# A change to a kernel

A Trainium2 kernel in Tile. Each change is traced through the code before it is run; then its result is given, and at the end why.

## The inputs

From the reference program:

~~~python
D_MODEL = 1024
BATCH = 1
SEQ = 1024
DEPTH = 1
D_MIX = 1024
POOL_WINDOWS = (2, 4, 8, 16)
POOL_WIDTH = 512
POOL_GROUP = POOL_WIDTH // len(POOL_WINDOWS)
N_HEADS = 8
N_KV_HEADS = 2
HEAD_DIM = 64
ATTN_WIDTH = N_HEADS * HEAD_DIM
KV_WIDTH = N_KV_HEADS * HEAD_DIM
N_IDX_HEADS = 8
IDX_DIM = 64
TOPK_MAX = 256
ROPE_THETA = 10000.0
Q_BLOCK = 128
EPS = 1e-6
SPLITS = (POOL_WIDTH, POOL_WIDTH, ATTN_WIDTH, KV_WIDTH, KV_WIDTH, ATTN_WIDTH,
          N_IDX_HEADS * IDX_DIM, IDX_DIM, N_IDX_HEADS)
D_IN_PROJ = 2888
kernel_name = "hybrid_pool_dsa_parallel_heads"
_drawn_inputs = setup_inputs
def setup_inputs(seed: int = 0) -> dict:
    key = jax.random.key(seed)
    ks = jax.random.split(key, 12)
    f32 = jnp.float32
    x = jax.random.normal(ks[0], (BATCH, SEQ, D_MODEL), f32)
    c = jax.random.normal(ks[1], (BATCH, D_MODEL), f32)
    norm_w = 1.0 + 0.1 * jax.random.normal(ks[2], (DEPTH, D_MODEL), f32)
    w_ada = jax.random.normal(ks[3], (DEPTH, D_MODEL, 3 * D_MODEL), f32) * D_MODEL ** -0.5
    b_ada = 0.01 * jax.random.normal(ks[4], (DEPTH, 3 * D_MODEL), f32)
    w_in = jax.random.normal(ks[5], (DEPTH, D_MODEL, D_IN_PROJ), f32) * D_MODEL ** -0.5
    q_norm_w = 1.0 + 0.1 * jax.random.normal(ks[6], (DEPTH, HEAD_DIM), f32)
    k_norm_w = 1.0 + 0.1 * jax.random.normal(ks[7], (DEPTH, HEAD_DIM), f32)
    w_pool = jax.random.normal(ks[8], (DEPTH, len(POOL_WINDOWS), POOL_GROUP, POOL_GROUP), f32) * POOL_GROUP ** -0.5
    pool_scale = 1.0 + 0.1 * jax.random.normal(ks[9], (DEPTH, POOL_WIDTH), f32)
    w_out = jax.random.normal(ks[10], (DEPTH, D_MIX, D_MODEL), f32) * D_MIX ** -0.5
    return {"x": x, "c": c, "norm_w": norm_w, "w_ada": w_ada, "b_ada": b_ada,
            "w_in": w_in, "q_norm_w": q_norm_w, "k_norm_w": k_norm_w,
            "w_pool": w_pool, "pool_scale": pool_scale, "w_out": w_out}
def setup_inputs(seed=0):
    import zlib
    import numpy as np
    out = dict(_drawn_inputs(seed))
    spreads = {}
    factors = {'b_ada': 5.547, 'q_norm_w': 8.0, 'k_norm_w': 8.0}
    for name, (base, spread) in spreads.items():
        noise = np.random.default_rng([zlib.crc32(name.encode()), seed]).standard_normal(out[name].shape)
        drawn = base * np.exp(spread * noise) if base else spread * noise
        out[name] = __import__('jax').numpy.asarray(drawn.astype(out[name].dtype))
    for name, factor in factors.items():
        out[name] = (out[name] * factor).astype(out[name].dtype)
    return out
~~~

## The kernel

This version passes the check below.

~~~python
from contextlib import ExitStack
import concourse.bass as bass
import concourse.tile as tile
from concourse import mybir
from concourse._compat import with_exitstack
F32 = mybir.dt.float32
F32R = mybir.dt.float32r
BF16 = mybir.dt.bfloat16
U16 = mybir.dt.uint16
I32 = mybir.dt.int32
AF = mybir.ActivationFunctionType
OP = mybir.AluOpType
AX = mybir.AxisListType
PSUM = bass.MemoryType.PSUM
P = 128
S = 1024
NT = 8
NH = 8
TOPK = 256
EPS = 1e-6
NEG = -3.0e38
MASK_NEG = -1.0e30
KVW = 328
NBIG = 35
KEYS = 33 * P
WORDER = [0, 9, 10, 11, 12, 13, 14, 15, 16, 1, 2, 3, 4, 5, 6, 7, 8]
SEL_RATE = 0.8
PV_LAG = 2
FILL_RATE = 0.75
SWAP16 = [(i + 16) % 32 for i in range(32)]
@with_exitstack
def hybrid_layer(ctx, tc, xT, cT, nwT, badaT, wada, wq3, wet, wkv, qnw, knw, wpool,
                 pscale, wout, cosT, sinT, cosS, sinS, wcnt, ident_in, rowk, outT):
    nc = tc.nc
    V, A, G, PE = nc.vector, nc.scalar, nc.gpsimd, nc.tensor
    ctx.enter_context(tc.manual_schedule())
    cp = ctx.enter_context(tc.tile_pool(name="const", bufs=1))
    sp = ctx.enter_context(tc.tile_pool(name="small", bufs=2))
    rp = ctx.enter_context(tc.tile_pool(name="ring", bufs=2))
    bp = ctx.enter_context(tc.tile_pool(name="big", bufs=NBIG))
    dp = ctx.enter_context(tc.tile_pool(name="spill", bufs=1, space=bass.MemoryType.DRAM))
    p1 = ctx.enter_context(tc.tile_pool(name="ps1", bufs=4, space=PSUM))
    p2 = ctx.enter_context(tc.tile_pool(name="ps2", bufs=2, space=PSUM))
    cnt = [0]
    def nm(s):
        cnt[0] += 1
        return f"{s}_{cnt[0]}"
    def big(dt=F32, w=1024, s="b"):
        return bp.tile([P, w], dt, tag="b", name=nm(s))
    def ring(tag, shape, dt, bufs, pool=None):
        return (pool or rp).tile(shape, dt, tag=tag, name=nm(tag), bufs=bufs)
    def load(src, w=1024):
        t = ring("ld", [P, w], F32, 2)
        nc.sync.dma_start(t, src)
        return t
    def stage(w=512, parts=P):
        return ring("st", [parts, w], F32, 3)
    def small(s, w, dt=F32, bufs=2):
        return sp.tile([P, w], dt, tag=s, name=nm(s), bufs=bufs)
    def bank(w=512):
        return p1.tile([P, w], F32, tag="m", name=nm("m"))
    def pair():
        return p2.tile([P, 1024], F32, tag="s", name=nm("s"))
    def const(shape, dt, src=None, s="c"):
        t = cp.tile(shape, dt, name=nm(s))
        if src is not None:
            nc.sync.dma_start(t, src)
        return t
    def mm(out, lhsT, rhs, start, stop):
        PE.matmul(out, lhsT, rhs, start=start, stop=stop)
    def split_pool(src, hi, lo):
        G.tensor_scalar(hi, src, 1.0, 1.0, op0=OP.mult, op1=OP.mult)
        G.tensor_tensor(lo, src, hi.bitcast(F32), op=OP.subtract)
    def split_act(src, hi, lo):
        A.copy(hi, src)
        V.tensor_tensor(lo, src, hi.bitcast(F32), op=OP.subtract)
    class Streams:
        def __init__(self):
            self.items = []
        def add(self, gen, rate=1.0):
            self.items.append([gen, rate, 0.0])
        def tick(self):
            for it in list(self.items):
                it[2] += it[1]
                while it[2] >= 1.0:
                    it[2] -= 1.0
                    if next(it[0], self) is self:
                        self.items.remove(it)
                        break
        def drain(self):
            while self.items:
                for it in self.items:
                    it[2] = 1.0 - it[1]
                self.tick()
    side = Streams()
    def run(main):
        for _ in main:
            side.tick()
    def seq(*gens):
        for g in gens:
            yield from g
    def once(fn, *args):
        fn(*args)
        yield
    c_sb = const([P, 8], F32, cT)
    xt = []
    for j in range(NT):
        t = big(s="xt")
        nc.sync.dma_start(t, xT[j])
        xt.append(t)
        if j == 0:
            ident = const([P, P], F32, ident_in)
    nw_sb = const([P, 8], F32, nwT)
    bada_sb = const([P, 24], F32, badaT)
    ones = const([P, 1], F32)
    G.memset(ones, 1.0)
    eps_sb = const([P, 1], F32)
    G.memset(eps_sb, EPS)
    blk = const([P, 2], F32)
    G.memset(blk, 0.0)
    G.memset(blk[0:64, 0:1], 1.0)
    G.memset(blk[64:128, 1:2], 1.0)
    masks = {}
    for i in range(2):
        n = (i + 1) * P
        m = cp.tile([P, n], BF16, name=nm("mask"))
        G.memset(m, 0.0)
        G.affine_select(m[:, i * P:n], m[:, i * P:n], pattern=[[-1, P]], base=0, channel_multiplier=1,
                        compare_op=OP.is_ge, fill=MASK_NEG)
        masks[i] = m
    keys = const([P, KEYS], U16)
    def key(i):
        o = sum((q + 1) * P for q in range(2, i))
        return keys[:, o:o + (i + 1) * P]
    mod_sb = const([P, 24], F32)
    gs = const([P, 8], F32)
    scb = big(s="scb")
    rsb = big(s="rsb")
    def modulation(w, col):
        m = mod_sb[:, col:col + 1]
        V.scalar_tensor_tensor(w, w, 1.0, scb, op0=OP.mult, op1=OP.mult, accum_out=m)
        V.tensor_tensor(m, m, bada_sb[:, col:col + 1], op=OP.add)
    hhi, hlo = [], []
    whl, ada, q3 = {}, {}, {}
    def lead_loads(j):
        ada[j] = []
        for q in range(2):
            t = big(s="wa")
            nc.sync.dma_start(t, wada[2 * j + q])
            ada[j].append(t)
        if j % 2 == 0:
            q3[j // 2] = load(wq3[j // 2], 768)
    def lead_split(j):
        w = q3[j // 2][:, j % 2 * 384:(j % 2 + 1) * 384]
        whl[j] = (ring("wh", [P, 384], F32R, 3), ring("wl", [P, 384], F32R, 3))
        split_pool(w, *whl[j])
    def lead_mod(j):
        modulation(ada[j][0], 8 + j)
        V.scalar_tensor_tensor(gs[:, j:j + 1], mod_sb[:, 8 + j:9 + j], 1.0, nw_sb[:, j:j + 1],
                               op0=OP.add, op1=OP.mult)
        modulation(ada[j][1], j)
    def lead_hi(j, ps=None):
        xn = big(s="xn")
        hhi.append(big(F32R, s="hhi"))
        for c in ([slice(0, 512), slice(512, 1024)] if j == 0 else [slice(0, 1024)]):
            if ps is not None:
                V.tensor_tensor(xn[:, c], xt[j][:, c], ps[:, c], op=OP.mult)
            else:
                G.tensor_tensor(xn[:, c], xt[j][:, c], rsb[:, c], op=OP.mult)
            A.activation(xn[:, c], xn[:, c], AF.Identity, scale=gs[:, j:j + 1], bias=mod_sb[:, j:j + 1])
            A.copy(hhi[j][:, c], xn[:, c])
        return xn
    def lead_lo(j, xn):
        hlo.append(big(F32R, s="hlo"))
        V.tensor_tensor(hlo[j], xn, hhi[j].bitcast(F32), op=OP.subtract)
    acc3 = [pair(), pair()]
    acc3c = [bank(), bank()]
    def qcol(e, half):
        if e < 2:
            return acc3[e][:, half * 512:(half + 1) * 512]
        return acc3c[half]
    sc = const([P, 8], F32)
    A.activation(sc, c_sb, AF.Silu)
    warm = const([P, 1], F32)
    A.activation(warm, eps_sb, AF.Sqrt)
    ps_c = [bank(), bank()]
    for b in range(NT):
        PE.transpose(ps_c[b // 4][:, b % 4 * P:(b % 4 + 1) * P], sc[:, b:b + 1].to_broadcast([P, P]), ident)
    for b in range(2):
        V.tensor_copy(scb[:, b * 512:(b + 1) * 512], ps_c[b])
    acc = None
    for j in range(NT):
        sq = big(s="sq")
        A.activation(sq, xt[j], AF.Square)
        if acc is not None:
            V.tensor_tensor(acc, acc, sq, op=OP.add)
        else:
            acc = sq
    for j in range(3):
        lead_loads(j)
    lead_split(0)
    ps_r = bank(8)
    for b in range(NT):
        mm(ps_r[:, b:b + 1], acc[:, b * P:(b + 1) * P], ones, True, True)
    rs = const([P, 8], F32)
    lead_mod(0)
    A.activation(rs, ps_r, AF.Sqrt, scale=1.0 / 1024.0, bias=eps_sb)
    V.reciprocal(rs, rs)
    ps_b = pair()
    for b in range(NT):
        PE.transpose(ps_b[:, b * P:(b + 1) * P], rs[:, b:b + 1].to_broadcast([P, P]), ident)
    xn = lead_hi(0, ps_b)
    A.copy(rsb, ps_b)
    lead_split(1)
    lead_mod(1)
    wk, wkq = [], []
    def load_wk(t):
        n = len(range(3 * t, min(3 * t + 3, NT))) * KVW
        wkq.append((load(wkv[:, 3 * t * KVW:3 * t * KVW + n], n), n))
    def split_wk(t):
        w, n = wkq[t]
        hi, lo = big(F32R, n, "wkh"), big(F32R, n, "wkl")
        split_act(w, hi, lo)
        for q in range(n // KVW):
            wk.append((hi[:, q * KVW:(q + 1) * KVW], lo[:, q * KVW:(q + 1) * KVW]))
    for j in range(NT):
        nxt = None
        lead_lo(j, xn)
        if j + 1 < NT:
            nxt = lead_hi(j + 1)
        if j + 2 < NT:
            lead_split(j + 2)
            lead_mod(j + 2)
        if j + 3 < NT:
            lead_loads(j + 3)
        if 4 <= j < 7:
            load_wk(j - 4)
        if j >= 5:
            split_wk(j - 5)
        whi, wlo = whl[j]
        steps = [(whi, hhi[j], k, h) for k in range(1) for h in range(2)]
        order = [(k, h) for k in range(3) for h in range(2)]
        if j == 0:
            order = [(0, 0), (1, 0), (0, 1), (1, 1), (2, 0), (2, 1)]
        for k, half in order:
            wt, ht = ((whi, hhi[j]), (wlo, hhi[j]), (whi, hlo[j]))[k]
            for e in range(3):
                mm(qcol(e, half), wt[:, e * P:(e + 1) * P], ht[:, half * 512:(half + 1) * 512],
                   j == 0 and k == 0, j == NT - 1 and k == 2)
        xn = nxt
    tabs = {}
    for n, src in (("cos", cosT), ("sin", sinT)):
        tabs[n] = big(s=n)
        nc.sync.dma_start(tabs[n], src)
    cosS_sb = const([P, 8, 64], F32, cosS)
    sinS_sb = const([P, 8, 64], F32, sinS)
    rowk_sb = const([P, 18], F32, rowk)
    qnw_sb = const([P, 1], F32, qnw)
    knw_sb = const([P, 64], F32, knw)
    psc_sb = const([P, 4], F32, pscale)
    wcnt_sb = const([P, 4, 16], F32, wcnt)
    wp_sb = const([P, 4, P], F32, wpool)
    wt_load, wt_split = {}, {}
    def need_load(n):
        if n < 17 and n not in wt_load:
            wt_load[n] = load(wet[WORDER[n]])
    def need_split(c):
        n, kh = c // 2, c % 2
        if n < 17 and c not in wt_split:
            need_load(n)
            wt_split[c] = (ring("wh", [P, 512], F32R, 3), ring("wl", [P, 512], F32R, 3))
            split_pool(wt_load[n][:, kh * 512:(kh + 1) * 512], *wt_split[c])
    late = []
    def settle():
        while late:
            late.pop(0)()
    def etile(n, out_cb):
        ps = [bank(), bank()]
        for kh in range(2):
            need_split(2 * n + kh)
            need_load(n + 1)
            for half in range(2):
                if half == 1:
                    need_split(2 * n + kh + 1)
                for jj in range(4):
                    j = 4 * kh + jj
                    whi, wlo = wt_split[2 * n + kh]
                    for k, (wt, ht) in enumerate(((whi, hhi[j]), (wlo, hhi[j]), (whi, hlo[j]))):
                        mm(ps[half], wt[:, jj * P:(jj + 1) * P], ht[:, half * 512:(half + 1) * 512],
                           j == 0 and k == 0, j == NT - 1 and k == 2)
                settle()
                if kh == 1:
                    late.append(lambda half=half: out_cb(half, ps[half]))
                yield
    def rotate(x, n0, outs):
        xs = x[:, n0:]
        n = S - n0
        cos_sb, sin_sb = tabs["cos"][:, n0:], tabs["sin"][:, n0:]
        sw = big(w=n, s="sw")
        V.stream_shuffle(sw, xs, SWAP16)
        G.tensor_tensor(xs, xs, cos_sb, op=OP.mult)
        G.tensor_tensor(sw, sw, sin_sb, op=OP.mult)
        yield
        w = n // len(outs)
        for q, o in enumerate(outs):
            V.tensor_tensor(o, xs[:, q * w:(q + 1) * w], sw[:, q * w:(q + 1) * w], op=OP.add)
    def stack(x, ta, tb):
        A.copy(ta[0:64], x[0:64])
        A.copy(tb[64:128], x[64:128])
        V.tensor_tensor(ta[64:128], x[0:64], ta[0:64].bitcast(F32), op=OP.subtract)
        V.tensor_tensor(tb[0:64], x[64:128], tb[64:128].bitcast(F32), op=OP.subtract)
    def rope_rows(src, out):
        t2 = stage().rearrange("p (s d) -> p s d", s=8)
        s5 = src.rearrange("p s (a h i) -> p s a h i", a=2, h=2)
        t5 = t2.rearrange("p s (a h i) -> p s a h i", a=2, h=2)
        c5 = sinS_sb.rearrange("p s (a h i) -> p s a h i", a=2, h=2)
        for h in range(2):
            for aa in range(2):
                V.tensor_tensor(t5[:, :, aa, h, :], s5[:, :, aa, 1 - h, :], c5[:, :, aa, h, :], op=OP.mult)
        V.tensor_tensor(src, src, cosS_sb, op=OP.mult)
        for d in range(2):
            V.tensor_tensor(out[:, :, d, :], src, t2, op=OP.add)
    def dup_transpose(rows, hi, lo):
        ps = pair()
        for st in range(NT):
            PE.transpose(ps[:, st * P:(st + 1) * P], rows[:, st, :], ident)
        split_act(ps, hi, lo)
    vrow = big(s="vrow")
    krow = big(s="krow")
    kirow = stage()
    wi = const([P, 8, 8], F32)
    def key_value_rows():
        for st in range(NT):
            ps = bank(KVW)
            for j in range(NT):
                hi, lo = wk[j]
                for k, (ht, wt) in enumerate(((hhi[j], hi), (hlo[j], hi), (hhi[j], lo))):
                    mm(ps, ht[:, st * P:(st + 1) * P], wt, j == 0 and k == 0, j == NT - 1 and k == 2)
            def cb(st=st, ps=ps):
                A.copy(krow[:, st * P:(st + 1) * P], ps[:, 0:128])
                A.copy(vrow[:, st * P:(st + 1) * P], ps[:, 128:256])
                A.copy(kirow[:, st * 64:(st + 1) * 64], ps[:, 256:320])
                A.mul(wi[:, st, :], ps[:, 320:328], 0.125 * 8 ** -0.5)
            settle()
            late.append(cb)
            if st >= 5:
                need_load(0)
            if st == 6:
                need_split(0)
            yield
    qi = []
    def index_queries(x):
        yield from rotate(x, 256, [x[:, 256:]])
        yield
        ta, tb = big(F32R, S - 256, "qi"), big(F32R, S - 256, "qi")
        stack(x[:, 256:], ta, tb)
        qi.extend((ta, tb))
        yield
    qi_x = []
    for e in range(3):
        x = big(s="qix")
        if e < 2:
            A.copy(x, acc3[e])
        else:
            for half in range(2):
                A.copy(x[:, half * 512:(half + 1) * 512], qcol(e, half))
        qi_x.append(x)
    def gate_mods():
        for b in range(NT):
            modulation(load(wada[16 + b]), 16 + b)
            yield
    side.add(seq(*[index_queries(x) for x in qi_x]), 1.4)
    side.add(gate_mods(), 1.0)
    run(key_value_rows())
    settle()
    x3 = big(s="qix")
    ki_hi, ki_lo = big(F32R, s="kih"), big(F32R, s="kil")
    kid = ring("kt", [P, S], F32, 2).rearrange("p (s t d) -> p s t d", s=8, t=2)
    side.add(once(rope_rows, kirow.rearrange("p (s d) -> p s d", s=8), kid))
    run(etile(0, lambda half, ps: A.copy(x3[:, half * 512:(half + 1) * 512], ps)))
    side.drain()
    dup_transpose(kid.rearrange("p s t d -> p s (t d)"), ki_hi, ki_lo)
    ga_d = dp.tile([P, 4, S], F32, name="ga_d")
    mixp_d = dp.tile([P, 4, S], F32, name="mixp_d")
    def gates(e):
        def cb(half, ps):
            t = stage()
            A.activation(t, ps, AF.Silu)
            late.append(lambda: nc.sync.dma_start(ga_d[:, e, half * 512:(half + 1) * 512], t))
        return etile(1 + e, cb)
    side.add(index_queries(x3))
    run(gates(0))
    side.drain()
    score = {}
    s23 = big(w=896, s="score")
    score[2], score[3] = s23[:, 0:384], s23[:, 384:896]
    for i in range(4, NT):
        score[i] = big(w=(i + 1) * P, s="score")
    def index_scores():
        for i in (7, 6, 5, 4, 3, 2):
            n = (i + 1) * P
            for h in range(NH):
                ps = pair()
                qh = qi[h][:, i * P - 256:(i + 1) * P - 256]
                for c0 in range(0, n, 512):
                    c1 = min(n, c0 + 512)
                    mm(ps[:, c0:c1], qh, ki_hi[:, c0:c1], True, False)
                    mm(ps[:, c0:c1], qh, ki_lo[:, c0:c1], False, True)
                r = ring("kt", [P, S], F32, 2)
                A.activation(r[:, :n], ps[:, :n], AF.Relu)
                if h == 0:
                    V.tensor_scalar(score[i], r[:, :n], wi[:, i, 0:1], None, op0=OP.mult)
                else:
                    V.scalar_tensor_tensor(score[i], r[:, :n], wi[:, i, h:h + 1], score[i],
                                           op0=OP.mult, op1=OP.add)
                yield
            d = score[i][:, i * P:n]
            G.affine_select(d, d, pattern=[[-1, P]], base=0, channel_multiplier=1,
                            compare_op=OP.is_ge, fill=NEG)
    side.add(seq(gates(1), gates(2)), 1.0 / 6)
    run(index_scores())
    side.drain()
    tiles = list(range(2, NT))
    on_act = (6, 7)
    nt = len(tiles)
    def selection():
        W = [(i + 1) * P for i in tiles]
        c0, neg, sgn, kc = (small(s, nt, bufs=1) for s in ("c0", "neg", "sgn", "kc"))
        for q, i in enumerate(tiles):
            A.activation(ring("junk", [P, W[q]], BF16, 2), score[i], AF.Sign,
                         accum_out=c0[:, q:q + 1])
        yield
        V.tensor_tensor(neg, c0, rowk_sb[:, 0:nt], op=OP.is_lt)
        V.tensor_scalar(sgn, neg, -2.0, 1.0, op0=OP.mult, op1=OP.add)
        V.tensor_tensor(kc, neg, rowk_sb[:, nt:2 * nt], op=OP.mult)
        V.tensor_tensor(kc, kc, rowk_sb[:, 2 * nt:3 * nt], op=OP.add)
        def magnitude(q, i):
            m = ring("kt", [P, W[q]], F32, 2)
            A.activation(m, score[i], AF.Relu, scale=sgn[:, q:q + 1])
            return m.bitcast(U16)
        for q, i in enumerate(tiles):
            m = magnitude(q, i)
            V.tensor_copy(key(i), m[:, 1::2])
            yield
        def bisect(nbits, out):
            a0 = tiles.index(on_act[0])
            x = small("x", nt)
            V.memset(x[:, 0:a0], float(1 << (nbits - 1)))
            V.memset(x[:, a0:nt], float(1 << (nbits - 1)) - 0.5)
            for b in range(nbits - 1, -1, -1):
                c = small("c", nt)
                for q, i in enumerate(tiles):
                    if i in on_act:
                        A.activation(ring("ajunk", [P, W[q]], BF16, 1), key(i), AF.Sign,
                                     bias=x[:, q:q + 1], scale=-1.0, accum_out=c[:, q:q + 1])
                    else:
                        V.tensor_scalar(ring("junk", [P, W[q]], BF16, 2), key(i), x[:, q:q + 1], None,
                                        op0=OP.is_lt, op1=OP.add, accum_out=c[:, q:q + 1])
                yield
                a, y = small("a", nt), small("y", nt)
                V.tensor_tensor(a, c, kc, op=OP.is_le)
                V.scalar_tensor_tensor(y, a, float(1 << b), x, op0=OP.mult, op1=OP.add)
                if b:
                    x = small("x", nt)
                    V.tensor_scalar(x, y, -float(1 << (b - 1)), None, op0=OP.add)
                else:
                    V.tensor_scalar(out[:, 0:a0], y[:, 0:a0], -1.0, None, op0=OP.add)
                    V.tensor_scalar(out[:, a0:nt], y[:, a0:nt], -0.5, None, op0=OP.add)
        th, tl = small("th", nt, bufs=1), small("tl", nt, bufs=1)
        yield from bisect(15, th)
        for q, i in enumerate(tiles):
            m = magnitude(q, i)
            w, k2 = ring("selw", [P, W[q]], U16, 2), ring("selw", [P, W[q]], U16, 2)
            V.tensor_scalar(w, key(i), th[:, q:q + 1], 65535.0, op0=OP.is_gt, op1=OP.mult)
            V.scalar_tensor_tensor(k2, key(i), th[:, q:q + 1], m[:, 0::2], op0=OP.is_equal, op1=OP.mult)
            V.tensor_tensor(key(i), k2, w, op=OP.max)
            yield
        yield from bisect(16, tl)
        ti, tj = small("ti", nt, I32, 1), small("tj", nt, I32, 1)
        V.tensor_copy(ti, th)
        V.tensor_copy(tj, tl)
        V.tensor_scalar(ti, ti, 16, None, op0=OP.logical_shift_left)
        V.tensor_tensor(ti, ti, tj, op=OP.bitwise_or)
        nth = small("nth", nt, bufs=1)
        V.scalar_tensor_tensor(nth, ti.bitcast(F32), -1.0, sgn, op0=OP.mult, op1=OP.mult)
        sg = {}
        cg = small("cg", nt, bufs=1)
        def signs(q, i):
            sg[i] = ring("sg", [P, W[q]], BF16, 2)
            A.activation(sg[i], score[i], AF.Sign, bias=nth[:, q:q + 1], scale=1.0, accum_out=cg[:, q:q + 1])
        signs(0, tiles[0])
        for q, i in enumerate(tiles):
            if q + 1 < nt:
                signs(q + 1, tiles[q + 1])
            eq, cum = ring("selw", [P, W[q]], BF16, 2), ring("selw", [P, W[q]], U16, 2)
            V.tensor_scalar(eq, sg[i], 0.0, None, op0=OP.is_equal)
            V.tensor_tensor_scan(cum, eq, eq, 0.0, op0=OP.add, op1=OP.max)
            need = small("need", 1)
            V.tensor_scalar(need, cum[:, W[q] - 1:W[q]], cg[:, q:q + 1], 0.5, op0=OP.subtract, op1=OP.mult)
            V.tensor_scalar(need, need, float(TOPK - W[q] // 2), None, op0=OP.add)
            mk = key(i).bitcast(BF16)
            V.scalar_tensor_tensor(eq, cum, need, sg[i], op0=OP.is_le, op1=OP.add)
            V.tensor_scalar(mk, eq, 1.0, MASK_NEG, op0=OP.is_lt, op1=OP.mult)
            masks[i] = mk
            yield
    kT = []
    def attention_keys():
        ksq = big(s="ksq")
        kss = const([P, 16], F32)
        A.activation(ksq, krow, AF.Square)
        V.tensor_reduce(kss, ksq.rearrange("p (a d) -> p a d", d=64), axis=AX.X, op=OP.add)
        yield
        A.activation(kss, kss, AF.Sqrt, scale=1.0 / 64.0, bias=eps_sb)
        V.reciprocal(kss, kss)
        kn = krow.rearrange("p (a d) -> p a d", d=64)
        V.tensor_tensor(kn, kn, kss.unsqueeze(2).to_broadcast([P, 16, 64]), op=OP.mult)
        yield
        V.tensor_tensor(kn, kn, knw_sb.unsqueeze(1).to_broadcast([P, 16, 64]), op=OP.mult)
        yield
        k4 = krow.rearrange("p (s g d) -> p s g d", s=8, g=2)
        for g in range(2):
            kd = big(s="kd").rearrange("p (s t d) -> p s t d", s=8, t=2)
            rope_rows(k4[:, :, g, :], kd)
            yield
            yield
            kT.append((big(F32R, s="kh"), big(F32R, s="kl")))
            dup_transpose(kd.rearrange("p s t d -> p s (t d)"), *kT[g])
            yield
    rsq = const([P, 8, 8], F32)
    qx = []
    def queries(e):
        if e == 0:
            qx.extend(big(s="qx").rearrange("p (e s) -> p e s", e=4) for _ in range(4))
        sq, x = big(s="qsq"), big(s="qr")
        def after():
            pq = pair()
            for st in range(NT):
                mm(pq[:, st * 2:st * 2 + 2], sq[:, st * P:(st + 1) * P], blk, True, True)
            r = rsq[:, :, 2 * e:2 * e + 2]
            A.activation(r, pq[:, 0:16].rearrange("p (s h) -> p s h", h=2), AF.Sqrt, scale=1.0 / 64.0, bias=eps_sb)
            yield
            V.reciprocal(r, r)
            V.tensor_scalar(r, r, 0.125, None, op0=OP.mult)
            yield from rotate(x, 0, [q[:, e, :] for q in qx])
            yield
        def cb(half, ps):
            c = slice(half * 512, (half + 1) * 512)
            A.activation(sq[:, c], ps, AF.Square)
            A.activation(x[:, c], ps, AF.Copy, scale=qnw_sb)
            if half == 1:
                side.add(after(), 0.7)
        return etile(5 + e, cb)
    def pool_mixer(g):
        u, gp = big(s="u"), big(s="gp")
        def mix():
            cur = u
            win = 1
            for lv in range(g + 1):
                nx = big(s="nx")
                G.tensor_tensor(nx[:, win:], cur[:, win:], cur[:, 0:S - win], op=OP.add)
                G.tensor_copy(nx[:, 0:win], cur[:, 0:win])
                cur = nx
                win *= 2
                yield
            V.tensor_tensor(cur[:, 0:16], cur[:, 0:16], wcnt_sb[:, g, :], op=OP.mult)
            V.scalar_tensor_tensor(u, cur, 1.0 / win, u, op0=OP.mult, op1=OP.subtract)
            yield
            yield
            ps = pair()
            for half in range(2):
                c = slice(half * 512, (half + 1) * 512)
                mm(ps[:, c], wp_sb[:, g, :], u[:, c], True, True)
            yield
            for half in range(2):
                c = slice(half * 512, (half + 1) * 512)
                t = stage()
                V.scalar_tensor_tensor(t, ps[:, c], psc_sb[:, g:g + 1], gp[:, c], op0=OP.mult, op1=OP.mult)
                late.append(lambda c=c, t=t: nc.sync.dma_start(mixp_d[:, g, c], t))
            yield
        def cb_u(half, ps):
            A.copy(u[:, half * 512:(half + 1) * 512], ps)
        def cb_g(half, ps):
            A.activation(gp[:, half * 512:(half + 1) * 512], ps, AF.Silu)
            if half == 1:
                side.add(mix(), 1.0)
        yield from etile(9 + 2 * g, cb_u)
        yield from etile(10 + 2 * g, cb_g)
    vv = []
    def attention_values():
        for t in range(2):
            vv.append(big(F32R, s="vv"))
            v4 = vv[t].rearrange("p (a t d) -> p a t d", a=8, t=2)
            pv = vrow[:, t * 512:(t + 1) * 512].rearrange("p (a d) -> p a d", d=64)
            split_act(pv, v4[:, :, 0, :], v4[:, :, 1, :])
            yield
    side.add(selection(), SEL_RATE)
    side.add(attention_keys(), 0.4)
    run(gates(3))
    for e in range(4):
        run(queries(e))
    side.add(attention_values(), 0.2)
    for g in range(4):
        run(pool_mixer(g))
    settle()
    side.drain()
    settle()
    mixa = {}
    qs = {}
    def scores_of(i, g):
        n = (i + 1) * P
        c, off = i // 2, (i % 2) * P
        if g == 0:
            qq = big(F32R, s="qq").rearrange("p (e t s) -> p e t s", e=4, t=2)
            x = qx[c][:, :, off:off + P]
            stack(x, qq[:, :, 0, :], qq[:, :, 1, :])
            gt = ring("selw", [P, 4, P], F32, 2)
            nc.sync.dma_start(gt, ga_d[:, :, i * P:n])
            qs[i] = (qq, gt)
        qq = qs[i][0]
        mx, nb = small("mx", 4, bufs=4), small("nb", 4, bufs=4)
        per = min(4, 1024 // n)
        ex = []
        for q in range(4):
            ps = pair()
            qh = qq[:, 2 * g + q // 2, q % 2, :]
            for c0 in range(0, n, 512):
                c1 = min(n, c0 + 512)
                mm(ps[:, c0:c1], qh, kT[g][0][:, c0:c1], True, False)
                mm(ps[:, c0:c1], qh, kT[g][1][:, c0:c1], False, True)
            if q % per == 0:
                slot = big(w=per * n, s="ex")
            e = slot[:, (q % per) * n:(q % per + 1) * n]
            V.tensor_tensor_reduce(e, ps[:, :n], masks[i], scale=1.0, scalar=NEG,
                                   op0=OP.add, op1=OP.max, accum_out=mx[:, q:q + 1])
            ex.append(e)
            yield
        V.scalar_tensor_tensor(nb, mx, -1.0, rsq[:, i, 4 * g:4 * g + 4], op0=OP.mult, op1=OP.mult)
        qs[i, g] = (ex, nb)
    def softmax_of(i, g):
        ex, nb = qs[i, g]
        sm, ri = small("sume", 4, bufs=4), small("ri", 4, bufs=4)
        for q in range(4):
            h = 4 * g + q
            A.activation(ex[q], ex[q], AF.Exp, bias=nb[:, q:q + 1], scale=rsq[:, i, h:h + 1],
                         accum_out=sm[:, q:q + 1])
            V.reciprocal(ri[:, q:q + 1], sm[:, q:q + 1])
            G.tensor_scalar(ex[q], ex[q], ri[:, q:q + 1], 1.0, op0=OP.mult, op1=OP.mult)
            yield
    def values_of(i, g):
        c = i // 4
        ex = qs[i, g][0]
        gt = qs[i][1]
        if (c, g) not in mixa:
            mixa[c, g] = (big(F32R, s="mah"), big(F32R, s="mal"))
        mh, ml = (t.rearrange("p (e s) -> p e s", e=2) for t in mixa[c, g])
        ot = bank()
        pws = []
        def pv(kb):
            vt = vv[kb // 4][:, (kb % 4) * 256 + g * P:(kb % 4) * 256 + (g + 1) * P]
            mm(ot, vt, pws[kb][:, 0, :], kb == 0, False)
            mm(ot, vt, pws[kb][:, 1, :], False, kb == i)
        for kb in range(i + 1):
            pt = bank()
            for q in range(4):
                PE.transpose(pt[:, q * P:(q + 1) * P], ex[q][:, kb * P:(kb + 1) * P], ident)
            pw = big(F32R, s="pw").rearrange("p (t n) -> p t n", t=2)
            pws.append(pw)
            split_act(pt, pw[:, 0, :], pw[:, 1, :])
            if kb >= PV_LAG:
                pv(kb - PV_LAG)
            yield
        for kb in range(max(0, i + 1 - PV_LAG), i + 1):
            pv(kb)
        yield
        ob = stage(parts=64)
        om = stage(256)
        A.copy(ob, ot[64:128, :])
        V.tensor_tensor(ob, ot[0:64, :], ob, op=OP.add)
        o4 = ob.rearrange("p (e t s) -> p e t s", e=2, t=2)
        om3 = om.rearrange("p (e s) -> p e s", e=2)
        for t in range(2):
            V.tensor_copy(om3[t * 64:(t + 1) * 64], o4[:, :, t, :])
        G.tensor_tensor(om3, om3, gt[:, 2 * g:2 * g + 2, :], op=OP.mult)
        yield
        s0 = (i % 4) * P
        V.tensor_copy(mh[:, :, s0:s0 + P], om3)
        V.tensor_tensor(ml[:, :, s0:s0 + P], om3, mh[:, :, s0:s0 + P].bitcast(F32), op=OP.subtract)
    wo = {}
    def wo_load(n):
        if n < 16 and n not in wo:
            wo[n] = load(wout[n % 8])
    wo_s = {}
    def wo_split(c):
        n, kh = c // 2, c % 2
        if n < 16 and c not in wo_s:
            wo_load(n)
            wo_s[c] = (ring("wh", [P, 512], F32R, 3), ring("wl", [P, 512], F32R, 3))
            split_pool(wo[n][:, kh * 512:(kh + 1) * 512], *wo_s[c])
    def project(c):
        cs = slice(c * 512, (c + 1) * 512)
        mph, mpl = [], []
        for g in range(4):
            hl = big(F32R, s="mp")
            t = stage()
            nc.sync.dma_start(t, mixp_d[:, g, cs])
            split_pool(t, hl[:, 0:512], hl[:, 512:1024])
            mph.append(hl[:, 0:512])
            mpl.append(hl[:, 512:1024])
            yield
        for g in range(2):
            for e in range(2):
                mph.append(mixa[c, g][0][:, e * 512:(e + 1) * 512])
                mpl.append(mixa[c, g][1][:, e * 512:(e + 1) * 512])
        for dt in range(NT):
            n = 8 * c + dt
            xo = stage()
            nc.sync.dma_start(xo, xT[dt, :, cs])
            ps = bank()
            for kh in range(2):
                wo_split(2 * n + kh)
                wo_load(n + 1)
                wo_split(2 * n + kh + 1)
                whi, wlo = wo_s[2 * n + kh]
                for kk in range(4):
                    k = 4 * kh + kk
                    for q, (wt, mt) in enumerate(((whi, mph), (wlo, mph), (whi, mpl))):
                        mm(ps, wt[:, kk * P:(kk + 1) * P], mt[k], k == 0 and q == 0, k == NT - 1 and q == 2)
                    if kk % 2:
                        yield
            V.scalar_tensor_tensor(xo, ps, mod_sb[:, 16 + dt:17 + dt], xo, op0=OP.mult, op1=OP.add)
            nc.sync.dma_start(outT[dt, :, cs], xo)
    def interleave(*gens):
        gens = [g for g in gens if g is not None]
        while gens:
            for g in list(gens):
                if next(g, gens) is gens:
                    gens.remove(g)
            yield
    units = [(i, g) for i in range(NT) for g in range(2)]
    nu = len(units)
    for u in range(-2, nu):
        if u == 8:
            side.add(project(0), FILL_RATE)
        run(interleave(values_of(*units[u]) if u >= 0 else None,
                       scores_of(*units[u + 2]) if u + 2 < nu else None,
                       softmax_of(*units[u + 1]) if 0 <= u + 1 < nu else None))
    side.drain()
    run(project(1))
def _tables():
    import numpy as np
    half = 32
    e = -(np.arange(half, dtype=np.float32) / np.float32(half))
    freqs = (10000.0 ** e.astype(np.float64)).astype(np.float32)
    ang = np.arange(S, dtype=np.float32)[:, None] * freqs[None, :]
    cos = np.cos(ang.astype(np.float64)).astype(np.float32)
    sin = np.sin(ang.astype(np.float64)).astype(np.float32)
    ch = np.arange(64)
    f = (ch // 32) * 16 + ch % 16
    sign = np.where((ch % 32) < 16, -1.0, 1.0).astype(np.float32)
    cs = cos[:, f]
    sn = sin[:, f] * sign
    cosT = np.tile(cs.T, (2, 1))
    sinT = np.tile(sn.T, (2, 1))
    cosS = cs.reshape(8, P, 64).transpose(1, 0, 2)
    sinS = sn.reshape(8, P, 64).transpose(1, 0, 2)
    t = np.arange(16)
    wc = np.stack([w / np.minimum(t + 1, w) for w in (2, 4, 8, 16)]).astype(np.float32)
    wcnt = np.broadcast_to(wc[None], (P, 4, 16))
    w = np.arange(3, 9) * P
    f = np.where(w > 6 * P, 2, 1)
    rowk = np.concatenate([2 * TOPK - w, -f * (w - 255 - TOPK), w - f * TOPK])
    rowk = np.broadcast_to(rowk.astype(np.float32)[None], (P, 18))
    return dict(cosT=cosT, sinT=sinT, cosS=cosS, sinS=sinS, wcnt=wcnt,
                ident=np.eye(P, dtype=np.float32), rowk=rowk.astype(np.float32))
def _arrays(x, c, norm_w, w_ada, b_ada, w_in, q_norm_w, k_norm_w, w_pool, pool_scale, w_out):
    import numpy as np
    x, c, norm_w, w_ada, b_ada, w_in, q_norm_w, k_norm_w, w_pool, pool_scale, w_out = (
        np.asarray(a)[0] for a in (x, c, norm_w, w_ada, b_ada, w_in, q_norm_w, k_norm_w,
                                   w_pool, pool_scale, w_out))
    ch = np.arange(64)
    perm = (ch % 32 // 16) * 32 + (ch // 32) * 16 + ch % 16
    tb = _tables()
    a = {}
    a["xT"] = x.T.reshape(8, P, S)
    a["cT"] = c.reshape(8, P).T
    a["nwT"] = norm_w.reshape(8, P).T
    a["badaT"] = b_ada.reshape(24, P).T
    wt = w_ada.T.reshape(24, P, 1024)
    order = [b for j in range(8) for b in (8 + j, j)] + list(range(16, 24))
    a["wada"] = wt[order]
    sp = np.cumsum((512, 512, 512, 128, 128, 512, 512, 64, 8))
    u, gp, q, k, v, ga, qi, ki, wi = np.split(w_in, sp[:-1], axis=1)
    def heads(w):
        return w.reshape(1024, -1, 64)[:, :, perm].reshape(1024, -1)
    q, k, qi, ki = heads(q), heads(k), heads(qi), heads(ki)
    a["wq3"] = qi[:, :384].reshape(4, 2, P, 384).transpose(0, 2, 1, 3).reshape(4, P, 768)
    def et(w, e):
        return w[:, e * P:(e + 1) * P].reshape(8, P, P).transpose(1, 0, 2).reshape(P, 1024)
    tiles = [et(qi, 3)]
    for g in range(4):
        tiles += [et(u, g), et(gp, g)]
    tiles += [et(ga, e) for e in range(4)] + [et(q, e) for e in range(4)]
    a["wet"] = np.stack(tiles)
    kv = np.concatenate([k, v, ki, wi], axis=1)
    a["wkv"] = kv.reshape(8, P, KVW).transpose(1, 0, 2).reshape(P, 8 * KVW)
    a["qnw"] = np.tile(q_norm_w[perm], 2)[:, None]
    a["knw"] = np.broadcast_to(k_norm_w[perm][None], (P, 64))
    a["wpool"] = w_pool.transpose(1, 0, 2)
    a["pscale"] = pool_scale.reshape(4, P).T
    a["wout"] = np.stack([et(w_out, d) for d in range(8)])
    for n in ("cosT", "sinT", "cosS", "sinS", "wcnt", "ident", "rowk"):
        a[n] = tb[n]
    return {n: np.ascontiguousarray(t) for n, t in a.items()}
def kernel(**inputs):
    import numpy as np
    import concourse.bacc as bacc
    from concourse.bass_utils import run_bass_kernel_spmd
    arrays = _arrays(**inputs)
    nc = bacc.Bacc("TRN2", target_bir_lowering=False, num_devices=1)
    args = [nc.dram_tensor(n, t.shape, mybir.dt.from_np(t.dtype), kind="ExternalInput").ap()
            for n, t in arrays.items()]
    args.append(nc.dram_tensor("outT", (8, P, S), F32, kind="ExternalOutput").ap())
    with tile.TileContext(nc) as tc:
        hybrid_layer(tc, *args)
    r = run_bass_kernel_spmd(nc, [arrays], core_ids=[0])
    return np.ascontiguousarray(r.results[0]["outT"].reshape(1024, S).T).reshape(1, S, 1024)
~~~

## The check

Each version is built for the chip and then run in the instruction-level simulator with its race detector on. The run must end, and the outputs must be finite and agree with the reference within bounds. A version can fail by a data race, a semaphore race, a deadlock, NaN or inf, wrong values, a read of memory that it has not written, or a refusal by the build. The simulator fills memory that was never written with NaN and refuses most reads of bytes that still belong to an earlier tile. Tile gives a tile its slot at its first write; tiles of one tag take their slots in the order in which the code first writes them, while other ready work may be reordered; a deadlock over slots is found when the kernel is built.

## Change 1, to the kernel above

~~~diff
--- before.py
+++ after.py
@@ -22,6 +22,7 @@
 MASK_NEG = -1.0e30
 KVW = 328
 NBIG = 35
+WBUF = 4
 KEYS = 33 * P
 WORDER = [0, 9, 10, 11, 12, 13, 14, 15, 16, 1, 2, 3, 4, 5, 6, 7, 8]
 SEL_RATE = 0.8
@@ -152,7 +153,7 @@
             q3[j // 2] = load(wq3[j // 2], 768)
     def lead_split(j):
         w = q3[j // 2][:, j % 2 * 384:(j % 2 + 1) * 384]
-        whl[j] = (ring("wh", [P, 384], F32R, 3), ring("wl", [P, 384], F32R, 3))
+        whl[j] = (ring("wh", [P, 384], F32R, WBUF), ring("wl", [P, 384], F32R, WBUF))
         split_pool(w, *whl[j])
     def lead_mod(j):
         modulation(ada[j][0], 8 + j)
@@ -268,7 +269,7 @@
         n, kh = c // 2, c % 2
         if n < 17 and c not in wt_split:
             need_load(n)
-            wt_split[c] = (ring("wh", [P, 512], F32R, 3), ring("wl", [P, 512], F32R, 3))
+            wt_split[c] = (ring("wh", [P, 512], F32R, WBUF), ring("wl", [P, 512], F32R, WBUF))
             split_pool(wt_load[n][:, kh * 512:(kh + 1) * 512], *wt_split[c])
     late = []
     def settle():
@@ -278,10 +279,11 @@
         ps = [bank(), bank()]
         for kh in range(2):
             need_split(2 * n + kh)
+            need_split(2 * n + kh + 1)
             need_load(n + 1)
             for half in range(2):
                 if half == 1:
-                    need_split(2 * n + kh + 1)
+                    need_split(2 * n + kh + 2)
                 for jj in range(4):
                     j = 4 * kh + jj
                     whi, wlo = wt_split[2 * n + kh]
@@ -298,6 +300,7 @@
         cos_sb, sin_sb = tabs["cos"][:, n0:], tabs["sin"][:, n0:]
         sw = big(w=n, s="sw")
         V.stream_shuffle(sw, xs, SWAP16)
+        yield
         G.tensor_tensor(xs, xs, cos_sb, op=OP.mult)
         G.tensor_tensor(sw, sw, sin_sb, op=OP.mult)
         yield
@@ -324,6 +327,7 @@
         ps = pair()
         for st in range(NT):
             PE.transpose(ps[:, st * P:(st + 1) * P], rows[:, st, :], ident)
+        yield
         split_act(ps, hi, lo)
     vrow = big(s="vrow")
     krow = big(s="krow")
@@ -379,7 +383,7 @@
     side.add(once(rope_rows, kirow.rearrange("p (s d) -> p s d", s=8), kid))
     run(etile(0, lambda half, ps: A.copy(x3[:, half * 512:(half + 1) * 512], ps)))
     side.drain()
-    dup_transpose(kid.rearrange("p s t d -> p s (t d)"), ki_hi, ki_lo)
+    side.add(seq(dup_transpose(kid.rearrange("p s t d -> p s (t d)"), ki_hi, ki_lo), index_queries(x3)))
     ga_d = dp.tile([P, 4, S], F32, name="ga_d")
     mixp_d = dp.tile([P, 4, S], F32, name="mixp_d")
     def gates(e):
@@ -388,7 +392,6 @@
             A.activation(t, ps, AF.Silu)
             late.append(lambda: nc.sync.dma_start(ga_d[:, e, half * 512:(half + 1) * 512], t))
         return etile(1 + e, cb)
-    side.add(index_queries(x3))
     run(gates(0))
     side.drain()
     score = {}
@@ -458,14 +461,15 @@
                                         op0=OP.is_lt, op1=OP.add, accum_out=c[:, q:q + 1])
                 yield
                 a, y = small("a", nt), small("y", nt)
+                if b:
+                    V.tensor_scalar(y, x, -float(1 << (b - 1)), None, op0=OP.add)
+                    x = small("x", nt)
+                else:
+                    V.tensor_scalar(y[:, 0:a0], x[:, 0:a0], -1.0, None, op0=OP.add)
+                    V.tensor_scalar(y[:, a0:nt], x[:, a0:nt], -0.5, None, op0=OP.add)
+                    x = out
                 V.tensor_tensor(a, c, kc, op=OP.is_le)
-                V.scalar_tensor_tensor(y, a, float(1 << b), x, op0=OP.mult, op1=OP.add)
-                if b:
-                    x = small("x", nt)
-                    V.tensor_scalar(x, y, -float(1 << (b - 1)), None, op0=OP.add)
-                else:
-                    V.tensor_scalar(out[:, 0:a0], y[:, 0:a0], -1.0, None, op0=OP.add)
-                    V.tensor_scalar(out[:, a0:nt], y[:, a0:nt], -0.5, None, op0=OP.add)
+                V.scalar_tensor_tensor(x, a, float(1 << b), y, op0=OP.mult, op1=OP.add)
         th, tl = small("th", nt, bufs=1), small("tl", nt, bufs=1)
         yield from bisect(15, th)
         for q, i in enumerate(tiles):
@@ -486,7 +490,7 @@
         sg = {}
         cg = small("cg", nt, bufs=1)
         def signs(q, i):
-            sg[i] = ring("sg", [P, W[q]], BF16, 2)
+            sg[i] = ring("junk", [P, W[q]], BF16, 2)
             A.activation(sg[i], score[i], AF.Sign, bias=nth[:, q:q + 1], scale=1.0, accum_out=cg[:, q:q + 1])
         signs(0, tiles[0])
         for q, i in enumerate(tiles):
@@ -524,7 +528,7 @@
             yield
             yield
             kT.append((big(F32R, s="kh"), big(F32R, s="kl")))
-            dup_transpose(kd.rearrange("p s t d -> p s (t d)"), *kT[g])
+            yield from dup_transpose(kd.rearrange("p s t d -> p s (t d)"), *kT[g])
             yield
     rsq = const([P, 8, 8], F32)
     qx = []
@@ -536,6 +540,7 @@
             pq = pair()
             for st in range(NT):
                 mm(pq[:, st * 2:st * 2 + 2], sq[:, st * P:(st + 1) * P], blk, True, True)
+            yield
             r = rsq[:, :, 2 * e:2 * e + 2]
             A.activation(r, pq[:, 0:16].rearrange("p (s h) -> p s h", h=2), AF.Sqrt, scale=1.0 / 64.0, bias=eps_sb)
             yield
@@ -694,7 +699,7 @@
         n, kh = c // 2, c % 2
         if n < 16 and c not in wo_s:
             wo_load(n)
-            wo_s[c] = (ring("wh", [P, 512], F32R, 3), ring("wl", [P, 512], F32R, 3))
+            wo_s[c] = (ring("wh", [P, 512], F32R, WBUF), ring("wl", [P, 512], F32R, WBUF))
             split_pool(wo[n][:, kh * 512:(kh + 1) * 512], *wo_s[c])
     def project(c):
         cs = slice(c * 512, (c + 1) * 512)
~~~

### Trace

1. The diff, in order.
- `WBUF = 4`: rings `wh` and `wl` go from 3 to 4 slots in `lead_split`, `need_split` and `wo_split`.
- `etile`: splits chunks c and c+1 before the first half and c+2 in the second half (`wh`, `wl`, `ld`).
- `rotate`: a `yield` between `stream_shuffle` and the two GpSimd multiplies (pool `b`: `x` and `sw`).
- `dup_transpose`: becomes a generator, with a `yield` between the PE transposes and `split_act` (pair tag `s`, pool `b`).
- The key-index `dup_transpose` moves into `side`, ahead of `index_queries(x3)`. The later separate add is removed.
- `bisect`: the subtraction moves ahead of the compare (tags `y`, `x`, `out`).
- `signs`: tag `sg` becomes `junk`.
- `attention_keys`: uses `yield from dup_transpose`.
- `after()`: a `yield` between the `pq` matmuls and the Sqrt.

2. Does SBUF grow? `wh` and `wl` each gain one slot of 512*4 = 2048 B, so +4096 B. Tag `sg` held 2 slots of 1024*2 = 2048 B, so -4096 B. Tag `junk` already reaches W = 1024 in BF16. The net is 0 bytes.

3. Is the `wh` ring deep enough? In etile n with kh=0, chunks 2n, 2n+1 and 2n+2 are live. With kh=1 they are 2n+1, 2n+2 and 2n+3. Three of 4 slots are used. Chunk 2n+2 reads `wt_load[n+1]`, and `need_load(n+1)` stands before it. For n=0, `need_split(1)` reads `wt_load[0]`, loaded at st=5. For n=16, chunks 34 and 35 fail `n < 17`. The `ld` ring needs n and n+1 at most, and `wt_load[n]` has its last read before `need_load(n+2)`. This holds.

4. Does `bisect` compute the same? Old: x' = (a*2^b + x) - 2^(b-1). New: y = x - 2^(b-1), x' = a*2^b + y. At b=0 the constants -1 and -0.5 apply to their own columns and `x = out` receives a + y. All values are integers or halves below 2^17, exact in fp32. Both column ranges of `y` are written before it is read. Old `x` is read before the new tile is written.

5. Does `junk` lose a sign tile? `signs(q+1)` is written while sg[q] is live, so two slots. `signs(q+2)` follows the last reader of sg[q], the `scalar_tensor_tensor` with `sg[i]`. Two slots suffice.

6. Are generators all consumed, and are `ki_hi` and `qi` ready? `seq` runs the transposes and the split, then `index_queries(x3)`. `side.drain()` stands before `index_scores`, so `qi` has 8 entries in order and the ki tiles are written. The second caller uses `yield from`.

7. Can three `pair()` tiles be open, with 2 slots? Ticks are counted from `run(gates(3))`: gates 1-4, queries(0..3) at 5-8, 9-12, 13-16 and 17-20. `after(e)` is added by the next etile's first settle, before tick 9+4e. At rate 0.7 its steps 1..5 fall on its 2nd, 3rd, 5th, 6th and 8th ticks. `pq` is open over ticks 10-11, 14-15, 18-19 and 22-23. `attention_keys` at 0.4 takes step k at ceil(k/0.4): transposes for g=0 at 15, split at 18, and for g=1 at 25 and 28. At 18 the split precedes `after(2)` in the item list. At most two are open.

8. Does pool `b` still fit `NBIG = 35`? The new yields lengthen lives. Base from tick 1: hhi 8, hlo 8, tabs 2, vrow, krow, scores 5 (s23 and 4..7), so 25. `selection` needs about 50 steps at 0.8, so all scores live throughout the query ticks.

9. The old schedule first, as calibration. kT[0] was written at 15, and kd for g=1 at 18. That same `rope_rows` holds the last access of krow. Adds of `after(e)` came at its 5th tick: 13, 17, 21. Before tick 20, q3's first callback writes sq3 and x3. Live tiles are 24 (krow gone), qx 4, kT 2, kd1, x2, sw2, sq3, x3 = 35. This is exactly full. `index_scores` also sums to 16+2+2+8+2+5 = 35.

10. The new schedule.
- Tick 13: `sw0` is written.
- Tick 15: kd0 has its last read, by the PE transposes.
- Tick 16: adds(0) write qx. Live are 25 + x0, sw0, x1, sq2, x2 + 4 = 34, then 32 after x0 and sw0.
- Tick 17: `sw1` makes 33.
- Tick 18: `split_act` writes kh and kl, making 35. Then `pq` reads sq2, leaving 34: 25, qx 4, kT 2, x1, sw1, x2.
- Before tick 20, the q3 callback runs `A.activation(sq[:, c], ps, AF.Square)`, making 35, and `A.activation(x[:, c], ps, AF.Copy, scale=qnw_sb)`, which needs a 36th.

11. Who can free a slot for x3? krow is now freed only by `rope_rows` for g=1, step 8, at tick 20. Its closing add first-writes kd1, a `b` tile ordered after x3 in the tag. The other candidates, x1 and sw1, are freed by `V.tensor_tensor(o, ...)` of adds(1), step 5, at tick 20. `attention_keys` precedes `after(1)` in `side.items`, so on Vector kd1's write precedes those adds. Thus x3 waits for adds(1), adds(1) stand behind the kd1 write, and kd1 waits behind x3 for a slot. sq3 is read by `pq` only after its second half, itself behind x3 on ScalarE. PE cannot supply a release, because the remaining hhi and hlo readers run through etile 16.

12. Could reordering escape it? Adds(1) have ready operands, so a scheduler free to move them ahead of the kd1 write on Vector would free two slots. The kernel enters `tc.manual_schedule()`, whose exact freedom is not printed. If the written engine order is kept, the cycle closes. The Trainium skill (PSUM page) makes the VectorE and ScalarE queues strict FIFO, so the hardware cannot escape an order once emitted.

13. Weighing. Arithmetic, rings, pair slots and the SBUF total hold. The added yields push the pool from exactly 35 live tiles to 36, with a Vector-order cycle behind the excess. The forecast is a slot deadlock found at build. The doubt left is whether ready adds may overtake.

Verdict before the run: it deadlocks (chance of passing: 27 in 100).

### Result

The version deadlocked.

~~~text
DeadlockException: Deadlock detected!
Tile ld_559_2452 (needed by I-2453, InstDMACopy from kernel.py::55) is waiting for a slot of tag 'ld' of pool 'ring' (bufs=2); all of that tag's slots are held by ld_476_2165, ld_515_2305.
Tile qr_420_1989 (needed by I-2128, InstActivation from kernel.py::554) is waiting for a slot of tag 'b' of pool 'big' (bufs=35); all of that tag's slots are held by cos_111_522, hhi_104_470, hhi_53_214, hhi_58_234, hhi_65_272, hhi_73_312, hhi_80_350, hhi_88_390, hhi_96_430, hlo_102_467, hlo_108_498, hlo_56_231, hlo_63_269, hlo_71_309, hlo_78_347, hlo_86_387, hlo_94_427, kh_414_1954, kl_415_1955, krow_122_543, qr_343_1710, qr_376_1835, qsq_419_1988, qx_325_1625, qx_326_1626, qx_327_1627, qx_328_1628, score_182_1021, score_183_1022, score_184_1023, score_185_1024, score_186_1025, sin_112_524, s [cut]
If the tiles on a line above must be live at the same time, raise bufs= for their tag or give some of them another tag.
  line 828, in kernel: with tile.TileContext(nc) as tc:
~~~

## Trying a fix

Steps 10 and 11 of the trace found it. `qr_420` is `x` of `queries(3)`, the refused 36th tile; `krow_122`, `kh_414`, `kl_415`, `qr_343` and `qsq_419` sit among the printed holders, and the cut tail likely names `vrow` and the `sw` of `queries(1)`. `ld` is only queued behind.

~~~diff
--- before.py
+++ after.py
@@ -554,5 +554,5 @@
             A.activation(x[:, c], ps, AF.Copy, scale=qnw_sb)
             if half == 1:
-                side.add(after(), 0.7)
+                side.add(after(), 1.0)
         return etile(5 + e, cb)
     def pool_mixer(g):
@@ -600,5 +600,5 @@
             yield
     side.add(selection(), SEL_RATE)
-    side.add(attention_keys(), 0.4)
+    side.add(attention_keys(), 0.45)
     run(gates(3))
     for e in range(4):
~~~

All yields stay. The closing adds return to ticks 13, 17, 21 and 25, as before the change; g=0 splits at 16 and g=1 rotates at 18, freeing `krow` before `queries(3)` writes. Tag `b` then peaks at 35 at ticks 16 and 20, and reaches 34 at 25 because the tables are released at 24. Pair tiles stay at two. The risk is a miscounted life, since two peaks leave no spare slot. Chance of passing: 86 in 100.

The patched version passed the check.

The pass confirms that tag `b` no longer deadlocks; neither rate was tried alone, and the patched version was not run on a chip. The patch cures the fault by rate: every yield stays, but `after()` takes its steps on consecutive ticks. "`ld` is only queued behind" is an unproven reading, and the cut tail was guessed at. Ticks 16 and 20 are not the only points with no spare slot: `vv[1]` makes 35 at tick 30, and the second `nx` of `pool_mixer(1)` makes 35 at tick 38.

## Why change 1 failed

The rule, from the task's statement and the message: a tag's tiles take slots in written order, and a full tag waits, so the build deadlocks when every release that could serve a waiting first write stands behind that write or a later first write of the same tag. Before the change, the second `kd` and the last read of `krow` came at tick 18, ahead of the last `queries` callbacks, and exactly 35 tiles were live.

On a chip. The build stops while the instructions are being ordered, so no program exists and nothing reaches a chip.

The trace in hindsight. The forecast was right, with the right cause. Steps 9 to 11 decided it. Step 11 speaks of a single closing add, while the loop `for d in range(2)` makes two: the first first-writes kd1, the second reads krow last; the cycle is the same. The tick counts recount. Step 12 rested on the unprinted freedom of `tc.manual_schedule()`; the result settles that no escape was found, though the message does not print the kd1 and adds(1) edges. The pass of the patched version, which moves both releases ahead of x3, bears the count out. The trace did not foresee the second line, on `ld`. The 27 left for passing was that scheduling doubt.

To carry over. When yields are added to generators that share one slot pool, recount the live tiles tick by tick at the pool's fullest point, and, where a first write finds no free slot, check that some tile's release can still come without waiting for that write or for a later first write of the same tag.
